# A change to a kernel

A Trainium2 kernel in raw Bass. Each change is traced through the code before it is run; then its result is given, and at the end why.

## The inputs

From the reference program:

~~~python
D_MODEL = 1024
BATCH = 1
SEQ = 2048
DEPTH = 1
CHUNK = 64
ROPE_THETA = 10000.0
EPS = 1e-6
NEG_INF = -1e30
ATT_HEAD_DIM = 64
ATT_WIDTH = D_MODEL // 2
ATT_HEADS = ATT_WIDTH // ATT_HEAD_DIM
ATT_KV_HEADS = ATT_HEADS // 4
ATT_GROUP = ATT_HEADS // ATT_KV_HEADS
KV_WIDTH = ATT_KV_HEADS * ATT_HEAD_DIM
WINDOW = 128
WINDOW_CHUNKS = WINDOW // CHUNK
WIN_KEYS = WINDOW_CHUNKS * CHUNK
HGRN_WIDTH = D_MODEL - ATT_WIDTH
HGRN_EXPAND = 128
HGRN_HEADS = HGRN_WIDTH // HGRN_EXPAND
HGRN_HEAD_K = HGRN_EXPAND
HGRN_HEAD_V = HGRN_WIDTH // HGRN_HEADS
D_MIX = ATT_WIDTH + HGRN_WIDTH
_IN_SIZES = (ATT_WIDTH, KV_WIDTH, KV_WIDTH, ATT_WIDTH,
             HGRN_WIDTH, HGRN_WIDTH, HGRN_WIDTH, HGRN_WIDTH)
P_IN = int(sum(_IN_SIZES))
SPLIT_POINTS = tuple(int(v) for v in np.cumsum(_IN_SIZES)[:-1])
kernel_name = "hybrid_swa_sink_hgrn2_block"
_drawn_inputs = setup_inputs
def setup_inputs(seed: int = 0) -> dict:
    key = jax.random.key(seed)
    ks = jax.random.split(key, 8)
    x = jax.random.normal(ks[0], (BATCH, SEQ, D_MODEL), jnp.float32)
    w_norm_pre = 1.0 + 0.01 * jax.random.normal(ks[1], (DEPTH, D_MODEL), jnp.float32)
    w_in = jax.random.normal(ks[2], (DEPTH, D_MODEL, P_IN), jnp.float32) * D_MODEL ** -0.5
    attn_sinks = 0.5 * jax.random.normal(ks[3], (DEPTH, ATT_HEADS), jnp.float32)
    hgrn_lb = 0.1 * jax.random.normal(ks[4], (DEPTH + 1, HGRN_WIDTH), jnp.float32)
    hgrn_norm = 1.0 + 0.01 * jax.random.normal(ks[5], (DEPTH, HGRN_HEAD_V), jnp.float32)
    w_out = jax.random.normal(ks[6], (DEPTH, D_MIX, D_MODEL), jnp.float32) * D_MIX ** -0.5
    w_norm_post = 1.0 + 0.01 * jax.random.normal(ks[7], (DEPTH, D_MODEL), jnp.float32)
    return {"x": x, "w_norm_pre": w_norm_pre, "w_in": w_in, "attn_sinks": attn_sinks,
            "hgrn_lb": hgrn_lb, "hgrn_norm": hgrn_norm, "w_out": w_out,
            "w_norm_post": w_norm_post}
def setup_inputs(seed=0):
    import zlib
    import numpy as np
    out = dict(_drawn_inputs(seed))
    spreads = {}
    factors = {'w_norm_pre': 3.397, 'attn_sinks': 64.0, 'hgrn_norm': 37.797, 'w_norm_post': 46.243}
    for name, (base, spread) in spreads.items():
        noise = np.random.default_rng([zlib.crc32(name.encode()), seed]).standard_normal(out[name].shape)
        drawn = base * np.exp(spread * noise) if base else spread * noise
        out[name] = __import__('jax').numpy.asarray(drawn.astype(out[name].dtype))
    for name, factor in factors.items():
        out[name] = (out[name] * factor).astype(out[name].dtype)
    return out
~~~

## The kernel

This version passes the check below. Parts that the changes do not touch are left out, as marked.

~~~python
import math
from contextlib import ExitStack
import numpy as np
import concourse.bass as bass
from concourse import mybir
FP32 = mybir.dt.float32
FP32R = mybir.dt.float32r
INT32 = mybir.dt.int32
ALU = mybir.AluOpType
ACT = mybir.ActivationFunctionType
AX = mybir.AxisListType
P = 128
SEQ, D_MODEL = 2048, 1024
N = 512
TILES = SEQ // N
KT = D_MODEL // P
CHUNK = 64
CHUNKS = N // CHUNK
PAIRS = N // P
HEADS = 4
QT = 4
EPS = 1e-6
NEG_INF = -1e30
SCALE = 0.125
ROPE_THETA = 10000.0
K_TILE, V_TILE = 0, 1
# ... lines 27 to 29 left out
WT = OUT0 + KT
ROPE_TILES = [K_TILE] + [Q0 + j for j in range(QT)]
RAW_SLOTS = 4
SPLIT_SLOT = [s for r in (4, 4, 4, 4, 4, 4, 4, 3, 3) for s in range(r)]
SPLIT_SLOT = SPLIT_SLOT * (TILES - 1) + [w % 4 for w in range(WT)]
# ... lines 35 to 37 left out
XSQ = [s for s in range(PAIR0 + 3, OUT0) if (s - 1 - H0) % 4 != 0][:KT]
MIXA = {SCORES0 + CHUNKS + 4: (0, 1), SCORES0 + CHUNKS + 5: (2, 3)}
H_PARTS = {OUT0 + 1: (0, 1, 2), OUT0 + 2: (3, 4, 5), OUT0 + 3: (6, 7)}
XSUM = 2
V_TURN = SCORES0
LAST = [(b, k) for ks in (range(KT - 2), range(KT - 2, KT)) for b in (0, 1) for k in ks] + [(b, k) for b in (2, 3) for k in range(KT)]
def forget(h):
    return H0 + 4 * h
def query(h):
    return H0 + 4 * h + 1
def value(h):
    return H0 + 4 * h + 2
def gate(h):
    return H0 + 4 * h + 3
def out_step(h):
    return gate(h) + (4 if h < HEADS - 1 else 2)
def before(i):
    return next((j for j in range(i - 1, -1, -1) if SPLIT_SLOT[j] == SPLIT_SLOT[i]), None)
def split_at(s):
    return [w for w in (s + 2, s + 3) if w - s == (2 if w % WT in (0, 1, 2, 31, 32, 33) else 3)]
def splits(t, s):
    return [t * WT + w for w in split_at(s) if 2 < t * WT + w < FRESH]
LATE = 6
FRESH = WT + LATE
DVE_LOW = range(3, FRESH)
FIRST_SPLIT = 2
ENTRY = [(w, k - lag, part) for first, last in ((0, 4), (4, 6), (6, 8)) for w in (K_TILE, V_TILE)
         for k in range(first, last + 1) for lag, part in ((0, 0), (1, 1), (1, 2)) if first <= k - lag < last]
Y_POOL = (0, 2)
FOLDED = HEADS - 1
DVE_TURN = 1
FILL = {1: 1, 2: 2}
class Count:
    def __init__(self, sem, per_tile):
        self.sem, self.per_tile = sem, per_tile
    def start(self, engine):
        engine.sem_inc(self.sem, self.per_tile)
    def after(self, tile, i):
        assert -self.per_tile <= i < self.per_tile
        return tile * self.per_tile + (self.per_tile + i + 1)
def hybrid_block(nc, x, x_rows, weights, cos, sin, vectors, w_post, squares, out, kept):
    ctx = ExitStack()
    with ctx:
        def sb(name, shape, dt=FP32):
            return ctx.enter_context(nc.sbuf_tensor(name, [P] + shape, dt))
        def sem(name):
            return ctx.enter_context(nc.semaphore(name))
# ... lines 85 to 135 left out
        bank = [ctx.enter_context(nc.psum_tensor(f"bank{i}", [P, N], FP32)) for i in range(4)]
        head_b = bank[3]
        score_b, turn_b = (ctx.enter_context(nc.psum_tensor(n, [P, 2, N], FP32)) for n in ("score_b", "turn_b"))
        sum_b, att_o, value_b, out_b = turn_b[:, 0, :], turn_b[:, 0, :], turn_b[:, 1, :], turn_b[:, 1, :]
        def acc(w):
            return bank[w % 4 if w <= query(0) else w % 3]
# ... lines 142 to 151 left out
        def count(name, per_tile):
            return Count(sem(name), per_tile)
# ... lines 154 to 189 left out
        def loaded(sems, uses, tile, i, n=1):
            return (sems, tile * (16 * n * uses) + 16 * n * (i + 1))
        def wait_raw(engine, i):
            engine.wait_ge(w_loaded[i % RAW_SLOTS], 16 * (i // RAW_SLOTS + 1))
        def uses(slot, start, end):
            return SPLIT_SLOT[start:end].count(slot)
        def wait_saved(engine, i):
            slot = SPLIT_SLOT[i]
            engine.wait_ge(w_saved[slot], 32 * uses(slot, LATE, min(i, FRESH)))
        def wait_slot(engine, i):
            if before(i) is None:
                return
            tile, v = divmod(before(i), WT)
            if v in (OUT0 + 3, WT - 1):
                engine.wait_ge(y_done.sem, y_done.after(tile, 3 if v == OUT0 + 3 else 7))
            else:
                engine.wait_ge(tile_done.sem, tile_done.after(tile, v - (v > OUT0 + 3)))
        def wait_split(engine, tile, w):
            slot, i = SPLIT_SLOT[tile * WT + w], tile * WT + w
            if i < FRESH:
                engine.wait_ge(lo_split.sem, lo_split.after(tile, w))
            else:
                engine.wait_ge(w_ready[slot], 32 * uses(slot, FRESH, i + 1))
        def v_tok(t, h):
            return v_spare if t >= DVE_TURN and h % 2 else kv_tok[:, 1, :]
        def blocks_done(t, h):
            return (t - DVE_TURN) * HEADS + h + 1
        def square(ap, i, j):
            return by_pair(ap)[32 * i:32 * i + 32, :, 32 * j:32 * j + 32]
        def state_pairs(t):
            return PAIRS if t + 1 < TILES else PAIRS - 1
        def chunk(c, n=1):
            return slice(c * CHUNK, (c + n) * CHUNK)
        def by_pair(ap):
            return ap.rearrange("p (q n) -> p q n", q=PAIRS)
        def pair(p):
            return slice(p * P, (p + 1) * P)
# ... lines 227 to 229 left out
            def load_x(tile, k):
                if k == 0:
                    sp.wait_ge(h_lo_done.sem, h_lo_done.after(tile - 1, -1))
                    sp.wait_ge(x_squared.sem, x_squared.after(tile - 1, -1))
                    sp.wait_ge(finished.sem, finished.after(tile - 2, -1))
                    sp.wait_ge(finished_pool.sem, finished_pool.after(tile - 2, -1))
                sp.dma_start(x_in[:, k:k + 2, :],
                             x[bass.ts(tile, P), k * N:(k + 2) * N].rearrange("p (k n) -> p k n", n=N)).then_inc(x_quarter[k // 2], 16)
            def load_raw(i):
                if i >= RAW_SLOTS:
                    sp.wait_ge(lo_split.sem, lo_split.after(0, 0) + i - RAW_SLOTS)
                w, slot = i % WT, i % RAW_SLOTS
                sp.dma_start(w_raw[:, slot, :, :],
                             weights[w * P:(w + 1) * P, :].rearrange("p (k m) -> p k m", k=KT)).then_inc(w_loaded[slot], 16)
            def save_split(i):
                w, slot = i % WT, SPLIT_SLOT[i]
                sp.wait_ge(lo_split.sem, lo_split.after(0, 0) + i)
                for part, rows in ((w_hi, kept[0]), (w_lo, kept[1])):
                    sp.dma_start(rows[w * P:(w + 1) * P, :].rearrange("p (k m) -> p k m", k=KT),
                                 part[:, slot, :, :].bitcast(FP32)).then_inc(w_saved[slot], 16)
            def load_split(tile, w):
                slot = SPLIT_SLOT[tile * WT + w]
                wait_slot(sp, tile * WT + w)
                wait_saved(sp, tile * WT + w)
                for part, rows in ((w_hi, kept[0]), (w_lo, kept[1])):
                    sp.dma_start(part[:, slot, :, :].bitcast(FP32),
                                 rows[w * P:(w + 1) * P, :].rearrange("p (k m) -> p k m", k=KT)).then_inc(w_ready[slot], 16)
            def load_tables(t):
                sp.wait_ge(roped.sem, roped.after(t - 1, -1))
                sp.dma_start(cos_t[:, :], cos[bass.ts(t, P), :]).then_inc(tables_loaded, 16)
                sp.dma_start(sin_t[:, :], sin[bass.ts(t, P), :]).then_inc(tables_loaded, 16)
            def load_residual(t, half):
                k = half * KT // 2
                if t + 1 < TILES:
                    sp.wait_ge(h_lo_done.sem, h_lo_done.after(t + 1, k + KT // 2 - 1))
                else:
                    sp.wait_ge(h_lo_done.sem, h_lo_done.after(t, -1))
                    sp.wait_ge(x_squared.sem, x_squared.after(t, -1))
                    sp.wait_ge(finished.sem, finished.after(t - 1, -1))
                    sp.wait_ge(finished_pool.sem, finished_pool.after(t - 1, -1))
                sp.dma_start(x_in[:, k:k + KT // 2, :].rearrange("p (b h) n -> p b (h n)", h=2),
                             x_rows[bass.ds(t * N + half * 2 * P, 2 * P), :].rearrange("(b p) f -> p b f", p=P)).then_inc(res_loaded, 16)
            sp.dma_start(vec[:, :], vectors).then_inc(vec_loaded, 16)
            def load_half(w, half):
                k = slice(half * KT // 2, (half + 1) * KT // 2)
                sp.dma_start(w_raw[:, w, k, :], weights[w * P:(w + 1) * P, half * KT // 2 * P:(half + 1) * KT // 2 * P].rearrange(
                    "p (k m) -> p k m", m=P)).then_inc(w_half[w] if half == 0 else w_loaded[w], 16)
            def load_first_x(k):
                sp.dma_start(x_in[:, k:k + 2, :], x[0:P, k * N:(k + 2) * N].rearrange("p (k n) -> p k n", n=N)).then_inc(x_quarter[k // 2], 16)
# ... lines 279 to 316 left out
        def _(pe):
            for c in (tile_done, x_summed, y_done, values_turned, scored, turned, weighed, kv_turned, a_done, u_done, o_done, o_summed):
                c.start(pe)
            def sum_x(tile):
                pe.wait_ge(y_read.sem, y_read.after(tile, -4))
                pe.wait_ge(x_added.sem, x_added.after(tile, KT - 2))
                pe.matmul(sum_b, ones, x_acc[:, :], start=True, stop=True).then_inc(x_summed.sem, 1)
            def products(t, w, m, last):
                k, part = m // 3, m % 3
                s = SPLIT_SLOT[t * WT + w]
                stationary, moving = ((w_hi, h_hi), (w_lo, h_hi), (w_hi, h_lo))[part]
                mm = pe.matmul(acc(w)[:, :], stationary[:, s, k, :], moving[:, k, :],
                               start=(m == 0), stop=(m == 3 * KT - 1), skip_group_check=True)
                if last:
                    mm.then_inc(tile_done.sem, 1)
            def out_product(t, half, k, b, part):
                w = OUT0 + 4 * half + k // 2
                mix, weight = ((mix_hi, w_hi), (mix_lo, w_hi), (mix_hi, w_lo))[part]
                mm = pe.matmul(y_bank[half][b][:, :], mix[:, k, b * P:(b + 1) * P],
                               weight[:, SPLIT_SLOT[t * WT + w], (k % 2) * 4:(k % 2) * 4 + 4, :].rearrange("p a m -> p (a m)"),
                               start=(k == 0 and part == 0), stop=(k == KT - 1 and part == 2), skip_group_check=True)
                if k == KT - 1 and part == 2:
                    mm.then_inc(y_done.sem, 1)
                return mm
            def scores(t, q):
                if q == 0:
                    pe.wait_ge(roped.sem, roped.after(t, QT))
                    pe.wait_ge(y_read.sem, y_read.after(t, -1))
                else:
                    pe.wait_ge(m_sub.sem, m_sub.after(t, q - 1))
                for h in range(HEADS):
                    if gate(h) + 1 == SCORES0 + 2 * q and t < DVE_TURN:
                        pe.wait_ge(kv_ready.sem, kv_ready.after(t, h))
                for odd in range(2):
                    for hp in range(2):
                        for g in range(2):
                            half = slice(64 * g, 64 * g + 64)
                            mm = pe.matmul(score_b[:, g, pair(2 * odd + hp)],
                                           queries[half, hp, 2 * q + odd, :, :].rearrange("p j n -> p (j n)"),
                                           k_slots[half, q:q + PAIRS + odd + 1:PAIRS + odd, :], start=True, stop=True)
                mm.then_inc(scored.sem, 1)
            def turn(t, q):
                pe.wait_ge(gated.sem, gated.after(t, q - 1))
                pe.wait_ge(p_normed.sem, p_normed.after(t, q))
                if q == 0:
                    pe.wait_ge(v_win_ready.sem, v_win_ready.after(t, 0))
                for b in range(8):
                    for j in range(2):
                        half = slice(64 * j, 64 * j + 64)
                        mm = pe.transpose(turn_b[:, j, chunk(b)], probs[half, b, :], ident[half, half])
                mm.then_inc(turned.sem, 1)
            def weigh(t, q):
                pe.wait_ge(p_turned.sem, p_turned.after(t, q))
                for odd in range(2):
                    for g in range(2):
                        i = 4 * g + 2 * odd
                        mm = pe.matmul(att_o[64 * g:64 * g + 64, 2 * P * odd:2 * P * (odd + 1)], v_win[:, 2 * q + odd, 64 * g:64 * g + 64],
                                       probs_t[:, i:i + 2, :].rearrange("p h n -> p (h n)"), start=True, stop=True)
                mm.then_inc(weighed.sem, 1)
            def turn_values(t):
                pe.wait_ge(tile_read.sem, tile_read.after(t, V_TILE))
                pe.wait_ge(y_read.sem, y_read.after(t, -2))
                for p in range(PAIRS):
                    mm = pe.transpose(value_b[:, pair(p)], v_t[:, pair(p)], ident)
                mm.then_inc(values_turned.sem, 1)
            def turn_head(t, h):
                pe.wait_ge(m_sub.sem, m_sub.after(t, PAIRS - 1 if gate(h) >= SCORES0 + CHUNKS else (gate(h) - SCORES0) // 2))
                pe.wait_ge(o_rstd.sem, o_rstd.after(t, h - 2))
                for a, src in enumerate((k_mid, v_r)):
                    for p in range(PAIRS):
                        for j in range(2):
                            half = slice(64 * j, 64 * j + 64)
                            mm = pe.transpose(score_b[:, j, chunk(PAIRS * a + p)], src[half, pair(p)], ident[half, half])
                mm.then_inc(kv_turned.sem, 1)
            def head_scores(t, h):
                pe.wait_ge(k_mid_done.sem, k_mid_done.after(t, h))
                pe.wait_ge(tile_read.sem, tile_read.after(t, value(h)))
                if t < DVE_TURN:
                    turn_head(t, h)
                if t + 1 < TILES or h == 0:
                    pe.wait_ge(carried.sem, carried.after(t, h - 1))
                else:
                    pe.wait_ge(state_done.sem, state_done.after(t, h - 1))
                for p in range(PAIRS):
                    mm = pe.matmul(head_b[:, pair(p)], k_mid[:, pair(p)], q_mid[h % 2][:, pair(p)], start=True, stop=True)
                mm.then_inc(a_done.sem, 1)
            def head_states(t, h):
                pe.wait_ge(kv_ready.sem, kv_ready.after(t, h))
                if t >= DVE_TURN:
                    pe.wait_ge(k_blocks, blocks_done(t, h))
                pe.wait_ge(a_masked.sem, a_masked.after(t, h))
                for p in range(state_pairs(t)):
                    mm = pe.matmul(head_b[:, pair(p)], kv_tok[:, 0, pair(p)], v_tok(t, h)[:, pair(p)], start=True, stop=True)
                mm.then_inc(u_done.sem, 1)
            def head_out(t, h):
                pe.wait_ge(state_done.sem, state_done.after(t, h))
                pe.wait_ge(o_gated.sem, o_gated.after(t, h - 1))
                for p in range(PAIRS):
                    empty = t == 0 and p == 0
                    mm = pe.matmul(out_b[:, pair(p)], v_tok(t, h)[:, pair(p)], a_t[:, pair(p)],
                                   start=True, stop=empty, skip_group_check=True)
                    if not empty:
                        mm = pe.matmul(out_b[:, pair(p)], read_state[:, p, :], q_mid[h % 2][:, pair(p)],
                                       start=False, stop=True, skip_group_check=True)
                mm.then_inc(o_done.sem, 1)
            def head_sum(t, h):
                pe.wait_ge(o_low.sem, o_low.after(t, h))
                if h < FOLDED:
                    pe.wait_ge(o_rstd.sem, o_rstd.after(t, h - 1))
                    pe.matmul(score_b[:, 1, :], ones_r[:, :], o_sq_hi, start=True, stop=True).then_inc(o_summed.sem, 1)
                    return
                if t >= DVE_TURN:
                    pe.wait_ge(m_sub.sem, m_sub.after(t, PAIRS - 1))
                    pe.wait_ge(o_rstd.sem, o_rstd.after(t, h - 1))
                pe.matmul(score_b[:, 1, :], ones_r[:, :], o_sq_hi, start=True, stop=False, skip_group_check=True)
                pe.matmul(score_b[:, 1, :], ones_r[:, :], o_sq_lo, start=False, stop=True,
                          skip_group_check=True).then_inc(o_summed.sem, 1)
            def scores_at(t, h):
                if h == 0:
                    return (gate(0), 14) if t < DVE_TURN else (gate(0) + 1, 4)
                return gate(h), 16 if t == 0 or h == HEADS - 1 else 12
            def between(t, w, m):
                q, odd = divmod(w - SCORES0, 2)
                if w == XSUM and m == (0 if t else 16):
                    pe.wait_ge(stored[1], 32)
                    sum_x(t)
                if w == V_TURN and m == 4:
                    turn_values(t)
                if m == 4 and not odd:
                    if 0 <= q < PAIRS:
                        scores(t, q)
                    if 1 <= q <= PAIRS:
                        turn(t, q - 1)
                if w == out_step(0) and m == scores_at(t, 1)[1]:
                    weigh(t, PAIRS - 1)
                for h in range(HEADS):
                    if w == out_step(h) and m == (scores_at(t, h + 1)[1] if h < HEADS - 1 else 16):
                        head_out(t, h)
                    if (w, m) == scores_at(t, h):
                        head_scores(t, h)
                    if h and w == gate(h) + 1 and m == 20:
                        head_states(t, h)
                    if w == out_step(h) + 1 and m == (20 if h < HEADS - 1 else 18):
                        head_sum(t, h)
                if m == 20 and not odd and 1 <= q < PAIRS:
                    weigh(t, q - 1)
                if w == gate(0) + 1 and m == 20:
                    head_states(t, 0)
            pe.wait_ge(dve_setup, 1)
            for i in range(6):
                pe.matmul(head_b[:, 0:P], ones, ones, start=True, stop=True)
            for t in range(TILES):
                if t == 0:
                    for w, k, part in ENTRY:
                        if k == 0 and part == 0:
                            pe.wait_ge(y_read.sem, y_read.after(0, (2, 3)[w] - 8))
                            pe.wait_ge(hi_half[w], 1)
                        if k == 0 and part == 1:
                            pe.wait_ge(lo_half[w], 1)
                        if k == KT // 2 and part == 0:
                            pe.wait_ge(hi_split.sem, hi_split.after(0, w))
                        if k == KT // 2 and part == 1:
                            wait_split(pe, 0, w)
                        if w == K_TILE and part == 0:
                            for i in range(FILL.get(k, 0)):
                                pe.matmul(head_b[:, 0:P], ones, ones, start=True, stop=True)
                        if part == 0:
                            pe.wait_ge(h_hi_done.sem, h_hi_done.after(0, k))
                        if part == 2:
                            pe.wait_ge(h_lo_done.sem, h_lo_done.after(0, k))
                        products(t, w, 3 * k + part, 3 * k + part == 3 * KT - 1)
                for w in range(0 if t else V_TILE + 1, OUT0):
                    wait_split(pe, t, w)
                    if w < 4:
                        pe.wait_ge(y_read.sem, y_read.after(t, (2, 3, 1, 7)[w] - 8))
                    else:
                        pe.wait_ge(tile_read.sem, tile_read.after(t, w - (4 if w <= query(0) + 3 else 3)))
                    for m in range(3 * KT):
                        if w == 0 and m % 3 == 0:
                            pe.wait_ge(h_lo_done.sem, h_lo_done.after(t, m // 3))
                        between(t, w, m)
                        products(t, w, m, m == 3 * KT - 1)
                pe.wait_ge(mixa_lo.sem, mixa_lo.after(t, QT - 1))
                if t < DVE_TURN:
                    pe.wait_ge(kv_ready.sem, kv_ready.after(t, HEADS - 1))
                order = [(2 * w + i, b) for w in range(3) for b in range(4) for i in range(2)] + [(KT - 2, b) for b in range(4)]
                step = 3 * (KT - 1)
                for i, (k, b) in enumerate(order):
                    for part in range(3):
                        between(t, OUT0 + (3 * i + part) // step, (3 * i + part) % step)
                        if part == 0 and i % 8 == 0:
                            wait_split(pe, t, OUT0 + i // 8)
                        if part == 0 and k == 0 and b:
                            pe.wait_ge(tile_read.sem, tile_read.after(t, OUT0 - 4 + b))
                        if part == 0 and i % 8 == 0 and k == KT - 2:
                            pe.wait_ge(mixh_lo.sem, mixh_lo.after(t, HEADS - 2))
                        mm = out_product(t, 0, k, b, part)
                    if i % 8 == 7:
                        mm.then_inc(tile_done.sem, 1)
                pe.wait_ge(mixh_lo.sem, mixh_lo.after(t, HEADS - 1))
                for b in range(4):
                    for part in range(3):
                        mm = out_product(t, 0, KT - 1, b, part)
                if t + 1 < TILES:
                    for w in range(4):
                        wait_split(pe, t, OUT0 + 4 + w)
                        for b in range(4):
                            for k in (2 * w, 2 * w + 1):
                                for part in range(3):
                                    mm = out_product(t, 1, k, b, part)
                        if w < 3:
                            mm.then_inc(tile_done.sem, 1)
                else:
                    for b, k in LAST:
                        if b == 0 and k % 2 == 0:
                            wait_split(pe, t, OUT0 + 4 + k // 2)
                        for part in range(3):
                            out_product(t, 1, k, b, part)
        @block.scalar
        def _(act):
            for c in (hi_split, swapped, gate_ln, gate_sig, f_ln, f_sig, f_log, f_exp, p_exp, p_turned, v_win_ready, kv_ready,
                      o_squared, o_rstd, mixa_hi, mixh_hi, x_squared, h_hi_done, y_squared, x_rstd, y_rstd, act_step):
                c.start(act)
            act.preload_act_table_set("natural_log_exp_and_others")
            for i in range(2):
                act.dma_start(sq_in[:, i, :], squares[:, i * P:(i + 1) * P]).then_inc(stored[1], 16)
            links = [0]
            def then(tile, instruction):
                instruction.then_inc(act_step.sem, 1)
                act.wait_ge(act_step.sem, act_step.after(tile, links[0]))
                links[0] += 1
            def split_hi(i):
                wait_slot(act, i)
                wait_saved(act, i)
                wait_raw(act, i)
                act.activation(w_hi[:, SPLIT_SLOT[i], :, :], w_raw[:, i % RAW_SLOTS, :, :], ACT.Copy).then_inc(hi_split.sem, 1)
            def log1p_exp(tile, src, dst):
                then(tile, act.activation(dst, src, ACT.Abs))
                then(tile, act.activation(dst, dst, ACT.Exp, scale=-1.0))
                return act.activation(dst, dst, ACT.Ln, bias=1.0)
            def gate_first(t, i):
                act.wait_ge(tile_read.sem, tile_read.after(t, Z0 + i if i < QT else gate(i - QT)))
                act.wait_ge(gate_done.sem, gate_done.after(t, i - 1))
                log1p_exp(t, g_b[:, :], g_a[:, :]).then_inc(gate_ln.sem, 1)
            def gate_second(t, i):
                act.wait_ge(gate_arg.sem, gate_arg.after(t, i))
                act.activation(g_a[:, :], g_a[:, :], ACT.Exp).then_inc(gate_sig.sem, 1)
            def exp_scores(t, q):
                act.wait_ge(m_sub.sem, m_sub.after(t, q))
                act.activation(sink_d[:, :], sink_d[:, :], ACT.Exp, scale=SCALE)
                act.activation(probs[:, :, :], probs[:, :, :], ACT.Exp, scale=SCALE).then_inc(p_exp.sem, 1)
            def round_sums(t, h):
                act.wait_ge(o_folded, t * FOLDED + h + 1)
                act.activation(o_sq_hi, o_sq[:, :], ACT.Copy).then_inc(o_high, 1)
            def place_values(t, h):
                act.wait_ge(v_blocks, blocks_done(t, h))
                act.wait_ge(o_done.sem, o_done.after(t, h - 2))
                for i in range(4):
                    if i == 2 and 1 <= h <= FOLDED:
                        round_sums(t, h - 1)
                    for j in range(4):
                        copy = act.activation(square(v_tok(t, h), j, i), square(f_d[:, :], i, j), ACT.Copy)
                copy.then_inc(kv_ready.sem, 1)
            def rstd(tile, src, dst, width, bias=eps[:, :]):
                then(tile, act.activation(dst, src, ACT.Ln, scale=1.0 / width, bias=bias))
                return act.activation(dst, dst, ACT.Exp, scale=-0.5)
            def square_x(tile, k):
                act.wait_ge(x_quarter[k // 2], 16 * (tile + 1))
                if k:
                    act.wait_ge(x_added.sem, x_added.after(tile, k - 2))
                dst = x_acc if k == 0 else x_sq
                act.activation(dst[:, :], x_in[:, k, :], ACT.Square).then_inc(x_squared.sem, 1)
            def round_h(tile, k):
                act.activation(h_hi[:, k, :], x_in[:, k, :], ACT.Copy, scale=w_pre[:, k:k + 1]).then_inc(h_hi_done.sem, 1)
            def square_y(t, half, b):
                i = 4 * half + b
                act.wait_ge(y_done.sem, y_done.after(t, i))
                act.wait_ge(y_squared.sem, y_squared.after(t, i - 1))
                act.activation(f_c[:, :], y_bank[half][b][:, :], ACT.Square, accum_out=y_sq[:, i:i + 1]).then_inc(y_squared.sem, 1)
            act.wait_ge(vec_loaded, 16)
            act.wait_ge(x_head, 16)
            def first_hi(w, half):
                k = slice(half * KT // 2, (half + 1) * KT // 2)
                act.wait_ge(w_half[w] if half == 0 else w_loaded[w], 16)
                act.activation(w_hi[:, w, k, :], w_raw[:, w, k, :], ACT.Copy).then_inc(hi_half[w] if half == 0 else hi_split.sem, 1)
            round_h(0, 0)
            first_hi(K_TILE, 0)
            for k in range(1, KT):
                act.wait_ge(x_quarter[k // 2], 16)
                round_h(0, k)
                if k == 3:
                    first_hi(V_TILE, 0)
                    first_hi(K_TILE, 1)
                if k == 5:
                    first_hi(V_TILE, 1)
            split_hi(2)
            for k in range(KT):
                act.activation(q_gate[:, k, :], x_in[:, k, :], ACT.Square).then_inc(x_squared.sem, 1)
            for h in range(2):
                act.dma_start(w_post_t[:, h, :], w_post[:, h * N:(h + 1) * N]).then_inc(stored[0], 16)
            act.wait_ge(dve_setup, 2)
            act.activation(lb_e[:, :], lb_e[:, :], ACT.Exp).then_inc(act_setup, 1)
            for t in range(TILES):
                links[0] = 0
                for s in range(WT):
                    q, odd = divmod(s - SCORES0, 2)
                    h, kind = divmod(s - 1 - H0, 4) if H0 < s <= OUT0 else (0, None)
                    z = s - 1 - Z0 if 0 <= s - 1 - Z0 < QT else None
                    if s == XSUM:
                        act.wait_ge(x_summed.sem, x_summed.after(t, 0))
                        rstd(t, sum_b, x_scale[:, :], D_MODEL).then_inc(x_rstd.sem, 1)
                    for k in H_PARTS.get(s, ()) if t + 1 < TILES else ():
                        round_h(t + 1, k)
                    if s == K_TILE + 1:
                        for i in splits(t, s):
                            split_hi(i)
                    if s - 1 in ROPE_TILES:
                        r = ROPE_TILES.index(s - 1)
                        dst = (f_b, f_d)[r % 2]
                        act.wait_ge(tile_done.sem, tile_done.after(t, s - 1))
                        act.wait_ge(roped.sem, roped.after(t, r - 2))
                        act.wait_ge(k_mid_done.sem, k_mid_done.after(t, -1))
                        for b in range(4):
                            copy = act.activation(dst[32 * b:32 * b + 32, :], acc(s - 1)[32 * (b ^ 1):32 * (b ^ 1) + 32, :], ACT.Copy)
                        copy.then_inc(swapped.sem, 1)
                    if z is not None:
                        gate_first(t, z)
                    if kind == 0:
                        act.wait_ge(tile_read.sem, tile_read.after(t, forget(h)))
                        log1p_exp(t, f_b[:, :], f_a[:, :]).then_inc(f_ln.sem, 1)
                    if not odd and 1 <= q <= PAIRS:
                        act.wait_ge(turned.sem, turned.after(t, q - 1))
                        act.activation(probs_t[:, :, :].rearrange("p b (j n) -> p j b n", j=2),
                                       turn_b[:, :, :].rearrange("p j (b n) -> p j b n", b=8), ACT.Copy).then_inc(p_turned.sem, 1)
                    if kind == 1:
                        act.wait_ge(f_scan.sem, f_scan.after(t, h))
                        act.activation(f_b[:, :], f_c[:, :], ACT.Exp, scale=-1.0)
                        act.activation(to_mid[:, h % 2, :], g_mid[:, :], ACT.Exp)
                        act.activation(to_end[:, h % 2, :], by_pair(f_c[:, :])[:, :, P - 1], ACT.Exp)
                        act.activation(f_d[:, :], f_c[:, :], ACT.Exp).then_inc(f_exp.sem, 1)
                    if kind == 3:
                        gate_first(t, QT + h)
                    for head in range(HEADS):
                        if s == gate(head) and t < DVE_TURN:
                            act.wait_ge(kv_turned.sem, kv_turned.after(t, head))
                            act.activation(kv_tok[:, :, :].rearrange("p a (b j n) -> p j (a b) n", j=2, n=CHUNK),
                                           score_b[:, :, :].rearrange("p j (b n) -> p j b n", n=CHUNK), ACT.Copy).then_inc(kv_ready.sem, 1)
                    if z is not None:
                        gate_second(t, z)
                    if kind == 0:
                        act.wait_ge(f_arg.sem, f_arg.after(t, h))
                        act.activation(f_a[:, :], f_a[:, :], ACT.Exp).then_inc(f_sig.sem, 1)
                    if kind == 3:
                        gate_second(t, QT + h)
                    for head in range(HEADS):
                        if s == out_step(head) + 2:
                            act.wait_ge(head_mixed.sem, head_mixed.after(t, head))
                            act.activation(mix_hi[:, QT + head, :], h_mix[:, :], ACT.Copy).then_inc(mixh_hi.sem, 1)
                    for i in splits(t, s) if s > K_TILE + 1 or s + t == 0 else ():
                        split_hi(i)
                    if not odd and 0 <= q < PAIRS:
                        exp_scores(t, q)
                    if kind == 0:
                        act.wait_ge(f_gate.sem, f_gate.after(t, h))
                        act.activation(f_b[:, :], f_b[:, :], ACT.Ln).then_inc(f_log.sem, 1)
                    for head in range(HEADS):
                        if s == out_step(head):
                            if t >= DVE_TURN and head < HEADS - 1:
                                act.wait_ge(v_blocks, blocks_done(t, head + 1))
                            act.wait_ge(o_done.sem, o_done.after(t, head))
                            if head < FOLDED:
                                act.wait_ge(gate_done.sem, gate_done.after(t, QT + head))
                                act.activation(g_b[:, :], out_b, ACT.Square)
                                act.activation(g_a[0:64, :], out_b[64:128, :], ACT.Square)
                                act.activation(g_a[64:128, :], out_b[0:64, :], ACT.Square).then_inc(o_squared.sem, 1)
                            else:
                                act.activation(o_sq_hi, out_b, ACT.Square)
                                act.activation(o_sq[:, :], out_b, ACT.Square).then_inc(o_squared.sem, 1)
                        if s == out_step(head) + 1:
                            act.wait_ge(o_summed.sem, o_summed.after(t, head))
                            rstd(t, score_b[:, 1, :], o_scale[:, :], P).then_inc(o_rstd.sem, 1)
                    for head in range(HEADS):
                        if s == gate(head) and t >= DVE_TURN:
                            place_values(t, head)
                        elif s == gate(head) and 1 <= head <= FOLDED:
                            round_sums(t, head - 1)
                    if s == V_TURN:
                        turned_v = by_pair(value_b)
                        act.wait_ge(values_turned.sem, values_turned.after(t, 0))
                        act.activation(v_win[0:64, 0::2, :], turned_v[0:64, :, :], ACT.Copy)
                        act.activation(v_win[64:128, 2::2, :], turned_v[64:128, 0:PAIRS - 1, :], ACT.Copy)
                        act.activation(v_win[:, 1::2, :], turned_v, ACT.Copy).then_inc(v_win_ready.sem, 1)
                    for j in MIXA.get(s, ()):
                        act.wait_ge(gated.sem, gated.after(t, PAIRS - 1))
                        act.activation(mix_hi[:, j, :], q_gate[:, QT + j, :], ACT.Copy).then_inc(mixa_hi.sem, 1)
                    if s in XSQ and t + 1 < TILES:
                        square_x(t + 1, XSQ.index(s))
                    if s == OUT0 + 4:
                        for b in range(4):
                            square_y(t, 0, b)
                for b in range(4):
                    square_y(t, 1, b)
                    if b == 0:
                        act.wait_ge(y_biased.sem, y_biased.after(t, 0))
                    act.wait_ge(y_squared.sem, y_squared.after(t, 4 + b))
                    rstd(t, y_sq[:, 4 + b:5 + b], y_scale[:, b:b + 1], D_MODEL, y_bias[:, b:b + 1]).then_inc(y_rstd.sem, 1)
                if t + 1 < TILES:
                    for i in splits(t + 1, 0):
                        split_hi(i)
                    for b, cols in ((0, (0, 1)), (1, (0, 1)), (2, (0, 1)), (3, (0,)), (3, (1,))):
                        pieces = sum(2 - (i in Y_POOL) for i in range(b)) + cols[-1] + 1 - (b in Y_POOL)
                        act.wait_ge(finished.sem, finished.after(t, pieces - 1))
                        if b in Y_POOL:
                            act.wait_ge(finished_pool.sem, finished_pool.after(t, b // 2))
                        act.dma_start(out[bass.ds(t * N + b * P, P), cols[0] * N:(cols[-1] + 1) * N].rearrange("p (h n) -> p h n", n=N),
                                      q_gate[:, 2 * b + cols[0]:2 * b + cols[-1] + 1, :]).then_inc(stored[b // 2], 16)
            assert links[0] == act_step.per_tile, links[0]
        @block.vector
        def _(dve):
            for c in (tile_read, roped, gate_arg, f_gate, f_scan, a_masked, state_done, carried, o_gated,
                      head_mixed, m_sub, gated, p_normed, k_mid_done, gate_done, f_arg, f_d_scaled, h_lo_done, y_read, y_biased, finished, dve_step):
                c.start(dve)
            links = [0]
            def then(tile, instruction):
                instruction.then_inc(dve_step.sem, 1)
                dve.wait_ge(dve_step.sem, dve_step.after(tile, links[0]))
                links[0] += 1
            def low_h(tile, k):
                dve.wait_ge(h_hi_done.sem, h_hi_done.after(tile, k))
                dve.scalar_tensor_tensor(h_lo[:, k, :], x_in[:, k, :], w_pre[:, k:k + 1], h_hi[:, k, :],
                                         ALU.mult, ALU.subtract).then_inc(h_lo_done.sem, 1)
            def split_lo(i):
                dve.wait_ge(hi_split.sem, hi_split.after(0, 0) + i)
                if i in (DVE_LOW.start, DVE_LOW.stop):
                    dve.wait_ge(lo_split.sem, lo_split.after(0, 0) + i - 1)
                s = SPLIT_SLOT[i]
                dve.tensor_tensor(w_lo[:, s, :, :], w_raw[:, i % RAW_SLOTS, :, :], w_hi[:, s, :, :], ALU.subtract).then_inc(lo_split.sem, 1)
            dve.memset(ones, 1.0).then_inc(dve_setup, 1)
            dve.memset(by_pair(reset[:, :])[:, :, 1:P], 1.0)
            dve.memset(by_pair(reset[:, :])[:, :, 0:1], 0.0)
            dve.memset(eps[:, :], EPS)
            dve.wait_ge(vec_loaded, 16)
            def first_lo(w, half):
                k = slice(half * KT // 2, (half + 1) * KT // 2)
                dve.wait_ge(*((hi_half[w], 1) if half == 0 else (hi_split.sem, hi_split.after(0, w))))
                dve.tensor_tensor(w_lo[:, w, k, :], w_raw[:, w, k, :], w_hi[:, w, k, :],
                                  ALU.subtract).then_inc(lo_half[w] if half == 0 else lo_split.sem, 1)
            for k in range(KT):
                low_h(0, k)
                if k == 0:
                    first_lo(K_TILE, 0)
                if k == 3:
                    first_lo(V_TILE, 0)
                    first_lo(K_TILE, 1)
                if k == 5:
                    first_lo(V_TILE, 1)
            dve.wait_ge(hi_split.sem, hi_split.after(0, 2))
            dve.tensor_tensor(w_lo[:, 2, :, :], w_raw[:, 2, :, :], w_hi[:, 2, :, :], ALU.subtract).then_inc(lo_split.sem, 1)
            dve.tensor_tensor(lb_m[:, :], lb_in[:, 0:HEADS], lb_in[:, HEADS:], ALU.max).then_inc(lb_step, 1)
            dve.wait_ge(lb_step, 1)
            dve.tensor_tensor(lb_e[:, 0:HEADS], lb_in[:, 0:HEADS], lb_m[:, :], ALU.subtract)
            dve.tensor_tensor(lb_e[:, HEADS:], lb_in[:, HEADS:], lb_m[:, :], ALU.subtract).then_inc(dve_setup, 1)
            for k in range(2, KT, 2):
                dve.wait_ge(x_squared.sem, x_squared.after(0, k + 1))
                if k > 2:
                    dve.wait_ge(sum_step, k // 2 - 1)
                dve.tensor_tensor(q_gate[:, 0:2, :], q_gate[:, 0:2, :], q_gate[:, k:k + 2, :], ALU.add).then_inc(sum_step, 1)
            dve.wait_ge(sum_step, KT // 2 - 1)
            dve.tensor_tensor(x_acc[:, :], q_gate[:, 0, :], q_gate[:, 1, :], ALU.add).then_inc(x_added.sem, x_added.per_tile)
            dve.wait_ge(act_setup, 1)
            dve.tensor_tensor(lb_m[:, :], lb_e[:, 0:HEADS], lb_e[:, HEADS:], ALU.add).then_inc(lb_step, 1)
            dve.wait_ge(lb_step, 2)
            dve.reciprocal(lb_m[:, :], lb_m[:, :]).then_inc(lb_step, 1)
            dve.wait_ge(lb_step, 3)
            dve.tensor_tensor(lb[:, :], lb_e[:, 0:HEADS], lb_m[:, :], ALU.mult).then_inc(lb_step, 1)
            dve.wait_ge(lb_step, 4)
            dve.tensor_scalar(lb_rest[:, :], lb[:, :], -1.0, 1.0, ALU.mult, ALU.add)
            dve.tensor_scalar(sink8[:, :], sink_in, 1.0 / SCALE, None, ALU.mult)
            dve.wait_ge(stored[1], 32)
            dve.wait_ge(pool_setup, 1)
            def per_chunk(ap):
                return ap.rearrange("p (c n) -> p c n", n=CHUNK)
            def rope_turn(t, r):
                a, b = ((f_a, f_b), (f_c, f_d))[r % 2]
                if r == 0:
                    dve.wait_ge(tables_loaded, t * 32 + 32)
                    dve.wait_ge(x_rstd.sem, x_rstd.after(t, 0))
                    dve.tensor_tensor(cos_t[:, :], cos_t[:, :], x_scale[:, :], ALU.mult)
                    then(t, dve.tensor_tensor(sin_t[:, :], sin_t[:, :], x_scale[:, :], ALU.mult))
                dve.wait_ge(swapped.sem, swapped.after(t, r))
                dve.wait_ge(k_mid_done.sem, k_mid_done.after(t, -1))
                dve.tensor_tensor(a[:, :], acc(ROPE_TILES[r])[:, :], cos_t[:, :], ALU.mult).then_inc(tile_read.sem, 1)
                then(t, dve.tensor_tensor(b[:, :], b[:, :], sin_t[:, :], ALU.mult))
                if r == 0:
                    split = lambda ap: ap.rearrange("p (i s n) -> p s i n", s=2, n=CHUNK)
                    last = dve.tensor_tensor(k_t[:, :, 0:PAIRS, :], split(a[:, :]), split(b[:, :]), ALU.add)
                else:
                    dve.wait_ge(stored[0], t * 32 + 32)
                    last = dve.tensor_tensor(queries[:, (r - 1) // 2, :, (r - 1) % 2, :], per_chunk(a[:, :]),
                                             per_chunk(b[:, :]), ALU.add)
                last.then_inc(roped.sem, 1)
            def gate_scale(t, w, i):
                dve.wait_ge(tile_done.sem, tile_done.after(t, w))
                dve.wait_ge(gate_done.sem, gate_done.after(t, i - 1))
                if i > QT:
                    dve.wait_ge(o_folded, t * FOLDED + i - QT)
                dve.tensor_tensor(g_b[:, :], acc(w)[:, :], x_scale[:, :], ALU.mult).then_inc(tile_read.sem, 1)
            def gate_first(t, i):
                dve.wait_ge(gate_ln.sem, gate_ln.after(t, i))
                dve.scalar_tensor_tensor(g_a[:, :], g_b[:, :], 0.0, g_a[:, :], ALU.min, ALU.subtract).then_inc(gate_arg.sem, 1)
            def gate_second(t, i, dst):
                dve.wait_ge(gate_sig.sem, gate_sig.after(t, i))
                if i < QT:
                    dve.tensor_tensor(dst, g_b[:, :], g_a[:, :], ALU.mult).then_inc(gate_done.sem, 1)
                else:
                    dve.scalar_tensor_tensor(dst, g_b[:, :], w_head, g_a[:, :], ALU.mult, ALU.mult).then_inc(gate_done.sem, 1)
            def mask_head(t, h):
                dve.wait_ge(a_done.sem, a_done.after(t, h))
                if t:
                    dve.tensor_scalar(read_state[:, 0, :], carry[:, h, :], to_mid[:, h % 2, 0:1], None, ALU.mult)
                dve.copy_predicated(by_pair(a_t[:, :]), causal.unsqueeze(1).broadcast_to([P, PAIRS, P]),
                                    by_pair(head_b[:, :])).then_inc(a_masked.sem, 1)
# ... lines 839 to 855 left out
            def turn_keys(t, h):
                dve.wait_ge(k_mid_done.sem, k_mid_done.after(t, h))
                dve.wait_ge(u_done.sem, u_done.after(t, h - 1))
                for i in range(4):
                    for j in range(4):
                        last = dve.transpose(square(kv_tok[:, 0, :], j, i), square(k_mid[:, :], i, j))
                last.then_inc(k_blocks, 1)
            def gate_head(t, h):
                dve.wait_ge(gate_done.sem, gate_done.after(t, QT + h))
                dve.wait_ge(o_squared.sem, o_squared.after(t, h))
                dve.wait_ge(mixh_lo.sem, mixh_lo.after(t, h - 1))
                dve.tensor_tensor(h_mix[:, :], out_b, z_r[:, :], ALU.mult).then_inc(o_gated.sem, 1)
            def mix_head(t, h):
                dve.wait_ge(o_rstd.sem, o_rstd.after(t, h))
                dve.wait_ge(o_gated.sem, o_gated.after(t, h))
                dve.tensor_tensor(h_mix[:, :], h_mix[:, :], o_scale[:, :], ALU.mult).then_inc(head_mixed.sem, 1)
# ... lines 872 to 893 left out
            def softmax_sums(t, q):
                dve.wait_ge(p_exp.sem, p_exp.after(t, q))
                then(t, dve.reduce_sum(s_sum[:, :], probs[:, :, :], axis=AX.X))
                then(t, dve.tensor_tensor(s_sum[:, :], s_sum[:, :], sink_d[:, :], ALU.add))
                then(t, dve.reciprocal(s_inv[:, :], s_sum[:, :]))
                dve.tensor_tensor(probs[:, :, :], probs[:, :, :], s_inv[:, :].unsqueeze(2).broadcast_to([P, 8, P]),
                                  ALU.mult).then_inc(p_normed.sem, 1)
            def copy_y(t, half, b):
                dve.wait_ge(y_squared.sem, y_squared.after(t, 4 * half + b))
                dve.tensor_tensor(q_gate[:, 2 * b + half, :], y_bank[half][b][:, :], w_post_t[:, half, :], ALU.mult).then_inc(y_read.sem, 1)
            for t in range(TILES):
                links[0] = 0
                for s in range(WT):
# ... lines 907 to 914 left out
                    if kind == 3:
                        gate_scale(t, gate(h_of), QT + h_of)
                    if kind == 0:
                        dve.wait_ge(tile_done.sem, tile_done.after(t, forget(h_of)))
# ... lines 919 to 924 left out
                    for h in range(HEADS):
                        if s == out_step(h) + 1:
                            gate_head(t, h)
                        if s == out_step(h) + 2:
                            mix_head(t, h)
                            if h == HEADS - 1:
# ... lines 931 to 966 left out
                    for h in range(HEADS):
                        if s == out_step(h) - 1 and h < HEADS - 1:
                            carry_head(t, h)
                    if kind == 1:
# ... lines 971 to 991 left out
                    if kind == 0:
# ... lines 993 to 995 left out
                        dve.tensor_tensor(by_pair(f_c[:, :]), by_pair(f_c[:, :]), g_mid[:, :].unsqueeze(2).broadcast_to([P, PAIRS, P]),
                                          ALU.subtract).then_inc(f_scan.sem, 1)
                    if s == gate(0) and t >= DVE_TURN:
                        turn_keys(t, 0)
                    for i in splits(t, s):
# ... lines 1001 to 1017 left out
        def _(pool):
# ... lines 1019 to 1021 left out
            def split_lo(i):
                pool.wait_ge(hi_split.sem, hi_split.after(0, 0) + i)
                if i in (DVE_LOW.start, DVE_LOW.stop):
                    pool.wait_ge(lo_split.sem, lo_split.after(0, 0) + i - 1)
                s = SPLIT_SLOT[i]
                pool.tensor_tensor(w_lo[:, s, :, :], w_raw[:, i % RAW_SLOTS, :, :], w_hi[:, s, :, :], ALU.subtract).then_inc(lo_split.sem, 1)
            def add_x(tile, k):
                pool.wait_ge(x_squared.sem, x_squared.after(tile, k))
                pool.wait_ge(x_added.sem, x_added.after(tile, k - 2))
                pool.tensor_tensor(x_acc[:, :], x_acc[:, :], x_sq[:, :], ALU.add).then_inc(x_added.sem, 1)
# ... lines 1032 to 1037 left out
            for t in range(TILES):
                for s in range(WT):
                    q, odd = divmod(s - SCORES0, 2)
                    h_of, kind = divmod(s - 1 - H0, 4) if H0 < s <= OUT0 else (0, None)
                    for h in range(HEADS):
                        if s == out_step(h) and h < FOLDED:
                            pool.wait_ge(o_squared.sem, o_squared.after(t, h))
                            if t >= DVE_TURN:
# ... lines 1046 to 1048 left out
                            pool.tensor_tensor(o_sq[:, :], g_b[:, :], g_a[:, :], ALU.add).then_inc(o_folded, 1)
                            pool.wait_ge(o_high, t * FOLDED + h + 1)
                            pool.tensor_tensor(o_sq_hi[64:128, :], o_sq[64:128, :], o_sq_hi[64:128, :], ALU.subtract).then_inc(o_low.sem, 1)
                            pool.wait_ge(o_low.sem, o_low.after(t, h))
                        elif s == out_step(h) + 1 and h == FOLDED:
                            pool.wait_ge(o_squared.sem, o_squared.after(t, h))
                            pool.tensor_tensor(o_sq_lo, o_sq[:, :], o_sq_hi, ALU.subtract).then_inc(o_low.sem, 1)
# ... lines 1056 to 1060 left out
                    for h in range(HEADS):
                        if s == out_step(h) + 3 and h < HEADS - 1:
                            pool.wait_ge(mixh_hi.sem, mixh_hi.after(t, h))
                            pool.tensor_tensor(mix_lo[:, QT + h, :], h_mix[:, :], mix_hi[:, QT + h, :],
# ... lines 1065 to 1076 left out
def weight_tiles(w_in, w_out):
    head = lambda start, j: slice(start + 64 * j, start + 64 * j + 64)
    starts = np.cumsum([0, 512, 128, 128, 512, 512, 512, 512])
    q_a, k_a, v_a, z_a, q_r, f_r, i_r, z_r = (int(v) for v in starts)
    columns = [w_in[:, k_a:k_a + P], w_in[:, v_a:v_a + P]]
    for start in (q_a, z_a):
        columns += [w_in[:, head(start, j + QT * g)] for j in range(QT) for g in range(2)]
    for h in range(HEADS):
        columns += [w_in[:, start + P * h:start + P * (h + 1)] for start in (f_r, q_r, i_r, z_r)]
    columns = np.concatenate(columns, axis=1).reshape(KT, P, OUT0, P).transpose(2, 1, 0, 3)
    rows = [w_out[head(0, j + QT * g)] for j in range(QT) for g in range(2)] + [w_out[512:]]
    rows = np.concatenate(rows, axis=0).reshape(4, 2, P, 2, N).transpose(3, 0, 2, 1, 4)
    return np.concatenate([columns.reshape(OUT0 * P, KT * P), rows.reshape(KT * P, KT * P)], axis=0)
def rope_tables():
    half = 32
    inv = np.float32(ROPE_THETA) ** (-np.arange(half, dtype=np.float32) / np.float32(half))
    angle = inv[:, None] * np.arange(SEQ, dtype=np.float32)[None, :]
    cos, sin = np.cos(angle), np.sin(angle)
    cos, sin = np.concatenate([cos] * 4, axis=0), np.concatenate([-sin, sin, -sin, sin], axis=0)
    tiled = lambda a: np.ascontiguousarray(a.reshape(P, TILES, N).transpose(1, 0, 2).reshape(TILES * P, N), dtype=np.float32)
    return tiled(cos), tiled(sin)
def kernel(x, w_norm_pre, w_in, attn_sinks, hgrn_lb, hgrn_norm, w_out, w_norm_post):
# ... lines 1099 to 1117 left out
    aps = [nc.dram_tensor(name, a.shape, FP32, kind="ExternalInput").ap() for name, a in arrays.items()]
    out = nc.dram_tensor("out", (SEQ, D_MODEL), FP32, kind="ExternalOutput").ap()
    kept = [nc.dram_tensor(f"kept_{part}", (WT * P, KT * P), FP32, kind="Internal").ap() for part in ("hi", "lo")]
# ... lines 1121 to 1124 left out
~~~

## The check

Each version is built for the chip and then run in the instruction-level simulator with its race detector on. The run must end, and the outputs must be finite and agree with the reference within bounds. A version can fail by a data race, a semaphore race, a deadlock, NaN or inf, wrong values, a read of memory that it has not written, or a refusal by the build. The simulator fills memory that was never written with NaN and refuses most reads of bytes that still belong to an earlier tile. The race detector takes semaphore waits and drains, with what follows from them, as order. Queue order serves between TensorE's matmuls and transposes, except in the row-tile case below; on another engine it does not order a compute instruction's write after an earlier compute instruction's read, whatever the distance. It also counts as data races, when nothing orders them, two engines on one PSUM bank and 32-partition quadrant, reads included; two matmuls from different row tiles of one tiling mode into one bank and quadrant; and two Pool instructions in which different Q7 cores both read or both write the same 16 partitions, the cores being counted from each operand's start partition. A wait on an engine's compute instruction covers its earlier compute instructions. Most reads of SBUF or PSUM bytes last written under another tensor's name are refused, padding included.

## Change 1, to the kernel above

~~~diff
--- before.py
+++ after.py
@@ -454,9 +454,9 @@
                         head_out(t, h)
                     if (w, m) == scores_at(t, h):
                         head_scores(t, h)
-                    if h and w == gate(h) + 1 and m == 20:
+                    if h and w == gate(h) + 1 and m == 16:
                         head_states(t, h)
-                    if w == out_step(h) + 1 and m == (20 if h < HEADS - 1 else 18):
+                    if w == out_step(h) + 1 and m == (23, 23, 20, 18)[h]:
                         head_sum(t, h)
                 if m == 20 and not odd and 1 <= q < PAIRS:
                     weigh(t, q - 1)
@@ -572,8 +572,6 @@
                 act.wait_ge(v_blocks, blocks_done(t, h))
                 act.wait_ge(o_done.sem, o_done.after(t, h - 2))
                 for i in range(4):
-                    if i == 2 and 1 <= h <= FOLDED:
-                        round_sums(t, h - 1)
                     for j in range(4):
                         copy = act.activation(square(v_tok(t, h), j, i), square(f_d[:, :], i, j), ACT.Copy)
                 copy.then_inc(kv_ready.sem, 1)
@@ -698,7 +696,7 @@
                     for head in range(HEADS):
                         if s == gate(head) and t >= DVE_TURN:
                             place_values(t, head)
-                        elif s == gate(head) and 1 <= head <= FOLDED:
+                        if s == gate(head) and 1 <= head <= FOLDED:
                             round_sums(t, head - 1)
                     if s == V_TURN:
                         turned_v = by_pair(value_b)
~~~

### Trace

1. The hunks in order.
- PE `between`: `head_states(t, h)` for h = 1..3 moves from m 20 to m 16 of `gate(h) + 1`. It touches head_b, kv_tok, v_tok and u_done.
- PE `between`: `head_sum` moves to m = (23, 23, 20, 18)[h], so only h = 0 and 1 move. It touches score_b[:, 1], o_sq_hi and o_summed.
- ACT `place_values`: `round_sums(t, h - 1)` is removed from between the second and third group of four copies.
- ACT `s == gate(head)`: `elif` becomes `if`, so for t >= 1 `round_sums` follows `place_values`. It touches o_sq, o_sq_hi, o_high and kv_ready.

2. Numbers. Some constants are left out, but the printed spacing fixes them: Q0 = 2, Z0 = 6, H0 = 10, OUT0 = 26, WT = 34. Gates are 13, 17, 21, 25 and out_step is 17, 21, 25, 27. Weigh and turn order puts SCORES0 at 8.

3. Does every moved call still fire exactly once? `head_states` 1, 2, 3 fire at (18,16), (22,16), (26,16). `head_sum` 0, 1, 2, 3 fire at (18,23), (22,23), (26,20), (28,18). Input tiles run m 0..23, so 23 exists. Output steps have 3 * 7 = 21 values, m 0..20, and h = 2 and 3 keep 20 and 18. No call is lost.

4. Can head_states(1) at (18,16) overwrite head_b too early? It waits `kv_ready.after(t, 1)`, `k_blocks` for t >= 1, and `a_masked.after(t, 1)`. The last is on the DVE copy_predicated that reads head_b. head_scores(1) was issued at (17,12) or (17,16), and acc(w) for w > 11 uses banks 0..2 while head_b is bank 3. The waits travel with the call, so the write is ordered at m 16 too.

5. In the output loop, `tile_read.after(t, OUT0 - 4 + b)` falls at i = 2, 4, 6, that is m = 6, 12, 18. head_states(3) now precedes the wait for tile 25. Does it lean on that wait? It reads kv_tok and v_tok, covered by kv_ready and k_blocks, and writes head_b, covered by a_masked. The m 18 wait guards y_bank[0][3], whose product still comes after it.

6. Deadlock through the earlier head_states? At w = 18 and 22 PE posts nothing between m 16 and 20, since tile_done comes with m = 23. At w = 26 the first output tile_done comes at i = 7, flat product 23, past this span. a_masked(h) needs a_done(h), issued one tile earlier. So every wait still has the PE work that it needs already issued at m 16.

7. Later head_sum(0) at (18,23): ACT at s = 18 waits o_summed(0) only after gate_first and gate_second of head 1, which need tile 17, already done. PE at (18,23) needs o_rstd(-1), of the tile before or the start, and o_low(0), from ACT and Pool work at s = 17. DVE's `gate_scale` at s = 18 waits for o_folded, also from there. Tile 18's tile_done follows, with no wait on it ahead of o_low(0). No cycle appears.

8. score_b[:, 1] at t = 0: turn_head(1) at w = 17 writes both halves and ACT copies them with kv_ready(1). head_states(1) waits for that and is now ahead of head_sum(0) in PE order. The next turn_head(2) at w = 21 waits m_sub and o_rstd(0), the latter covering ACT's read of the sum. At t >= 1 no turn_head is issued. Nothing else writes score_b in m 20..23 of w = 18 or 22.

9. ACT order, t = 1, head 1, s = 17: o_squared(0), place_values(1) with v_blocks and o_done(-1), sixteen copies and kv_ready, then round_sums(0) waiting o_folded = 1*3 + 1 = 4. Previously both entry waits already preceded round_sums; only eight wait-free copies are added ahead of it. Pool waits at `o_high` for t*3 + h + 1, so its wait is merely met later. At t >= 1 Pool's three hidden lines could not be waiting on kv_ready(1), as the old round_sums inside place_values would then have hung.

10. Did a reader use kv_ready(h) to cover round_sums(h - 1)? PE reads o_sq_hi after `o_low`, which follows Pool's o_high wait. Pool next writes o_sq after its own o_high wait and o_low wait. ACT's last-head writes come after o_summed(2). Each is closed without kv_ready.

11. At t = 0, `place_values` is not called and the first branch was false, so `if` gives the same sequence as `elif`. For t >= 1 heads 1..3 get one round_sums each: three o_high increments per tile, matching `t * FOLDED + h + 1`.

12. carry_head and some DVE lines are left out. No operand, shape or value changes. The riskiest access is the head_states(3) write to head_b at (26,16), closed by `pe.wait_ge(a_masked.sem, a_masked.after(t, h))`. The forecast is a pass.

Verdict before the run: it passes the check (chance of passing: 93 in 100).

### Result

The version passed the check.

## Why change 1 passed

A near version deadlocked:

~~~text
DeadlockException: Deadlock detected!
simulate(): machine quiescent with 41 timeline(s) still parked — deadlock:
  core 0 I-1808: parked on SemWait { wait: SyncWait { sync_type: semaphore, id: 188, ant_name: Some("o_low"), wait_mode: sem_ge_imm, wait_value: Some(8), wait_reg: None }, receive_overhead_ns: 29 }
  core 0 I-201: parked on SemWait { wait: SyncWait { sync_type: semaphore, id: 173, ant_name: Some("h_lo_done"), wait_mode: sem_ge_imm, wait_value: Some(20), wait_reg: None }, receive_overhead_ns: 0 }
  core 0 I-5798: parked on SemWait { wait: SyncWait { sync_type: semaphore, id: 138, ant_name: Some("o_summed"), wait_mode: sem_ge_imm, wait_value: 
~~~

From that version to this one:

~~~diff
--- before.py
+++ after.py
@@ -457,5 +457,5 @@
                     if h and w == gate(h) + 1 and m == 16:
                         head_states(t, h)
-                    if w == out_step(h) + 1 and m == (23 if h < HEADS - 1 else 18):
+                    if w == out_step(h) + 1 and m == (23, 23, 20, 18)[h]:
                         head_sum(t, h)
                 if m == 20 and not odd and 1 <= q < PAIRS:
~~~

The easiest place to break is the trigger for `head_sum(t, 2)`. `out_step(2) + 1` is 26, which is OUT0, the first output step. There `between` is called with `(3 * i + part) % step` and `step = 3 * (KT - 1)` = 21, so m runs only 0 to 20. Input tiles run m 0 to 23. The tuple `(23, 23, 20, 18)[h]` keeps 20 for head 2 and 18 for head 3, so every call fires.

The near version used `23 if h < HEADS - 1 else 18`, so head 2's sum was never issued. ACT then likely stays at its `o_summed` wait for head 2 (the printed value is cut off), so it never squares head 3. `o_low` gets 4 at the start and 3 from heads 0 to 2, which makes 7. The message shows a wait for 8, which is `o_low.after(0, 3)`, the wait in `head_sum` for head 3. The wait on `h_lo_done` for 20 equals `after(1, 3)` in `load_residual(0, 0)`, a likely knock-on stall.

The earlier `head_states` call carries its kv_ready, k_blocks and a_masked waits with it. The later `round_sums` still precedes every printed user of o_high.

The rule comes from the code: a trigger on equality must name a value that the loop reaches.

The trace in hindsight. The forecast was right. Step 3 decided it: it fired every moved call and found m 0..23 on input tiles but 0..20 on output steps, exactly where the near version lost a call. Steps 4 to 6 close the earlier `head_states`, and steps 9 to 11 close the moved `round_sums`.

In step 2, "Weigh and turn order puts SCORES0 at 8" is a guess, since its definition is left out; the fault does not depend on it. Step 12 leaves carry_head and some DVE lines unseen. The pass settles for the simulator that these break nothing here; a chip run is not run.

To carry over. When a call is moved to another m in a schedule that fires on equality, check for each head that the loop at that step reaches the new value, especially where steps change from 24 products to 21.
